# A change to a kernel

A Trainium2 kernel in Tile. Each change is traced through the code before it is run; then its result is given, and at the end why.

## The inputs

From the reference program:

~~~python
D_MODEL = 1024
BATCH = 1
SEQ = 1024
DEPTH = 2
N_META = 16
BLOCK = 128
META_PAD = BLOCK - N_META
RMS_EPS = 1e-6
NEG_INF = -1e30
LRU_WIDTH = D_MODEL // 2
LRU_HEADS = 8
LRU_BLOCK_W = LRU_WIDTH // LRU_HEADS
CONV_W = 4
LRU_C = 8.0
ATT_HEADS = 8
ATT_KV_HEADS = 2
ATT_HEAD_DIM = 64
WINDOW = 128
ROPE_THETA = 500000.0
ROT_DIM = ATT_HEAD_DIM // 4
Q_WIDTH = ATT_HEADS * ATT_HEAD_DIM
KV_WIDTH = ATT_KV_HEADS * ATT_HEAD_DIM
AB_IN_WIDTH = 2 * LRU_WIDTH + Q_WIDTH + 2 * KV_WIDTH
AB_OUT_WIDTH = LRU_WIDTH + Q_WIDTH
SPLIT_AB = (LRU_WIDTH, 2 * LRU_WIDTH, 2 * LRU_WIDTH + Q_WIDTH, 2 * LRU_WIDTH + Q_WIDTH + KV_WIDTH)
RET_HEADS = 4
RET_QK_DIM = D_MODEL // RET_HEADS
RET_V_DIM = 2 * D_MODEL // RET_HEADS
RET_THETA = 10000.0
RET_IN_WIDTH = 6 * D_MODEL
SPLIT_RET = (D_MODEL, 2 * D_MODEL, 4 * D_MODEL)
D_FF = -(-8 * D_MODEL // (3 * 256)) * 256
kernel_name = 'hybrid_rglru_swa_retention_block'
F32 = jnp.float32
~~~

The reference program's inputs, by name, type and shape:

~~~text
x: float32 [1, 1024, 1024]
meta_tokens: float32 [16, 1024]
mix_norm_ab: float32 [1, 1024]
ab_w_in: float32 [1, 1024, 1792]
lru_conv_w: float32 [1, 4, 512]
lru_conv_b: float32 [1, 512]
lru_w_a: float32 [1, 8, 64, 64]
lru_b_a: float32 [1, 8, 64]
lru_w_i: float32 [1, 8, 64, 64]
lru_b_i: float32 [1, 8, 64]
lru_lambda: float32 [1, 512]
q_norm: float32 [1, 64]
k_norm: float32 [1, 64]
attn_sinks: float32 [1, 8]
ab_w_out: float32 [1, 1024, 1024]
mix_norm_ret: float32 [1, 1024]
ret_w_in: float32 [1, 1024, 6144]
ret_w_out: float32 [1, 2048, 1024]
ffn_norm: float32 [2, 1024]
ffn_w_gu: float32 [2, 1024, 5632]
ffn_w_down: float32 [2, 2816, 1024]
~~~

## The kernel

This version passes the check below.

~~~python
from contextlib import ExitStack
import concourse.bass as bass
import concourse.tile as tile
from concourse import mybir
from concourse._compat import with_exitstack
F32 = mybir.dt.float32
F32R = mybir.dt.float32r
AF = mybir.ActivationFunctionType
ALU = mybir.AluOpType
AX = mybir.AxisListType
PSUM = bass.MemoryType.PSUM
P = 128
D = 1024
KD = 8
NM = 16
S = 1024
T = NM + S
HN = (528, 512)
H0 = (0, 528)
CH = ((0, 0, 264), (0, 264, 528), (1, 0, 512))
CHX = ((0, 16, 528), (1, 0, 512))
FT = 22
GROUPS = ((0, 1, 2, 3), (4, 5, 6, 7), (8, 9, 10, 11), (12, 13, 14, 15), (16, 17, 18, 19), (20, 21))
EPS = 1e-6
NH = 4
LOGG = tuple(1.0 - 2.0 ** (-5.0 - h) for h in range(NH))
W = 531
PK = {}
_o = 0
for _n, _w in (("g0", 8), ("g1", 8), ("g2", 8), ("g3", 8), ("cw", 16), ("cb", 4), ("ba", 4), ("bi", 4),
               ("lam", 4), ("sink", 8)):
    PK[_n] = _o
    _o += _w
NPK = _o
CK = {}
_o = 0
for _n, _w in (("ident", 128), ("ones", 128), ("kd", 4), ("kd0", 4), ("dq", 4), ("dq2", 4)):
    CK[_n] = _o
    _o += _w
NCK = _o
C0 = {}
_o = 0
for _n, _w in (("mask", 272), ("cos", 72), ("sin", 72), ("rep", 64), ("bm", 256)):
    C0[_n] = _o
    _o += _w
NC0 = _o
def block(b):
    if b == 0:
        return 0, 0, NM
    t = NM + P * (b - 1)
    return (0, t, P) if b <= 4 else (1, t - 528, P)
@with_exitstack
def tile_hybrid(ctx: ExitStack, tc, hT, wfm, wqkv, wo0, lruw, pk, qkg, ck, c0, ret_tab, ret_m,
                wgu0, wd0, wgu1, wd1, wr, wrv, wro, out):
    nc = tc.nc
    cp = ctx.enter_context(tc.tile_pool(name="cp", bufs=1))
    stg = ctx.enter_context(tc.tile_pool(name="stg", bufs=1))
    sl = ctx.enter_context(tc.tile_pool(name="sl", bufs=50))
    pp = ctx.enter_context(tc.tile_pool(name="pp", bufs=1, space=PSUM))
    uid = [0]
    def nm(s):
        uid[0] += 1
        return f"{s}{uid[0]}"
    def slot(s, dt=F32):
        return sl.tile([P, W], dt, tag="s", name=nm(s))
    def bank(tag="ax"):
        return pp.tile([P, 512], F32, tag=tag, bufs=5 if tag == "ps" else 3, name=nm(tag))
    pkt = cp.tile([P, NPK], F32, name="pkt")
    ckt = cp.tile([P, NCK], F32, name="ckt")
    mhalf = cp.tile([P, 16], F32, name="mhalf")
    nc.vector.memset(mhalf, -0.5)
    ident = ckt[:, CK["ident"]:CK["ident"] + P]
    ones = ckt[:, CK["ones"]:CK["ones"] + P]
    def par(n, i=0, w=1):
        return pkt[:, PK[n] + i:PK[n] + i + w]
    def cst(n, i=0, w=1):
        return ckt[:, CK[n] + i:CK[n] + i + w]
    def f32(ap):
        return ap.bitcast(F32)
    def unit(src, early=True, eng=nc.vector, pool=None):
        with tc.high_priority() if early else ExitStack():
            raw = stg.tile([P, 1024], F32, tag="raw", bufs=2, name=nm("raw"))
            nc.sync.dma_start(raw, src)
            hi = (pool or stg).tile([P, 1024], F32R, tag="hi", bufs=1 if pool else 3, name=nm("hi"))
            nc.scalar.copy(hi, raw)
            lo = (pool or stg).tile([P, 1024], F32R, tag="lo", bufs=1 if pool else 3, name=nm("lo"))
            eng.tensor_tensor(out=lo, in0=raw, in1=f32(hi), op=ALU.subtract)
        return hi, lo
    def mm3(ps, terms, first=True, last=True):
        n = len(terms)
        for i, ((ah, al), (bh, bl)) in enumerate(terms):
            nc.tensor.matmul(ps, ah, bh, start=first and i == 0, stop=False)
            nc.tensor.matmul(ps, ah, bl, start=False, stop=False)
            nc.tensor.matmul(ps, al, bh, start=False, stop=last and i == n - 1)
    def wterm(u, kk, m0, mw, stride):
        a = kk * stride + m0
        return u[0][:, a:a + mw], u[1][:, a:a + mw]
    def xterm(x, a, b):
        return x[0][:, a:b], x[1][:, a:b]
    def pow_mhalf(t, np_, n):
        nc.gpsimd.tensor_tensor(out=t, in0=t, in1=mhalf[:np_, :n], op=ALU.pow)
    rcols = {}
    def split(ht, kk, hf, gname):
        n = HN[hf]
        g = par(gname, kk)
        xh = slot("xh", F32R)
        nc.scalar.activation(xh[:, :n], ht[:, :n], AF.Copy, scale=g)
        xl = slot("xl", F32R)
        nc.vector.scalar_tensor_tensor(out=xl[:, :n], in0=ht[:, :n], scalar=g, in1=f32(xh[:, :n]),
                                       op0=ALU.mult, op1=ALU.subtract)
        return xh, xl
    def square(ht, kk, hf, acc, eng=nc.gpsimd):
        n = HN[hf]
        if kk == 0:
            nc.scalar.activation(acc[:, :n], ht[:, :n], AF.Square)
        else:
            sq = slot("sq")
            nc.scalar.activation(sq[:, :n], ht[:, :n], AF.Square)
            eng.tensor_tensor(out=acc[:, :n], in0=acc[:, :n], in1=sq[:, :n], op=ALU.add)
    def split_gain(ht, kk, hf, gname, acc):
        x = split(ht, kk, hf, gname)
        square(ht, kk, hf, acc)
        return x
    def stats(acc, hf, tag):
        blocks = range(0, 5) if hf == 0 else range(5, 9)
        rc = cp.tile([P, 9], F32, tag=f"rc{hf}", bufs=2, name=nm("rc"))
        big = [b for b in blocks if b > 0]
        ps = bank()
        for b in big:
            _, c, n = block(b)
            nc.tensor.matmul(ps[:, b:b + 1], acc[:, c:c + n], ones[:, 0:1], start=True, stop=True)
        nc.vector.tensor_scalar(rc[:, big[0]:big[-1] + 1], ps[:, big[0]:big[-1] + 1], 1.0 / D, EPS,
                                op0=ALU.mult, op1=ALU.add)
        pow_mhalf(rc[:, big[0]:big[-1] + 1], P, len(big))
        if hf == 0:
            ps = bank()
            nc.tensor.matmul(ps[:NM, 0:1], acc[:, 0:NM], ones[:, 0:1], start=True, stop=True)
            nc.vector.tensor_scalar(rc[:NM, 0:1], ps[:NM, 0:1], 1.0 / D, EPS, op0=ALU.mult, op1=ALU.add)
            pow_mhalf(rc[:NM, 0:1], NM, 1)
        R = sl.tile([P, W], F32, tag="R", bufs=3, name=nm("R"))
        ps = bank()
        for j, b in enumerate(big):
            dg = stg.tile([P, P], F32, tag="dg", bufs=2, name=nm("dg"))
            nc.vector.tensor_scalar(dg, ident, rc[:, b:b + 1], None, op0=ALU.mult)
            nc.tensor.matmul(ps[:, j * P:(j + 1) * P], ones, dg, start=True, stop=True)
        o = NM if hf == 0 else 0
        nc.scalar.copy(R[:, o:o + 512], ps)
        if hf == 0:
            dg = stg.tile([P, P], F32, tag="dg", bufs=2, name=nm("dg"))
            nc.vector.tensor_scalar(dg[:NM, :NM], ident[:NM, :NM], rc[:NM, 0:1], None, op0=ALU.mult)
            ps = bank()
            nc.tensor.matmul(ps[:, :NM], ones[:NM, :], dg[:NM, :NM], start=True, stop=True)
            nc.scalar.copy(R[:, 0:NM], ps[:, :NM])
        return rc, R
    def mul(out_, a, b, eng=None):
        (eng or nc.vector).tensor_tensor(out=out_, in0=a, in1=b, op=ALU.mult)
    def to_hilo(hi, lo, src):
        nc.scalar.copy(hi, src)
        nc.vector.tensor_tensor(out=lo, in0=src, in1=f32(hi), op=ALU.subtract)
    def load_h(kk, hf, eng):
        t = slot("h")
        eng.dma_start(t[:, :HN[hf]], hT[kk, :, H0[hf]:H0[hf] + HN[hf]])
        return t
    acc = [slot("acc0"), slot("acc1")]
    xn = [[None, None] for _ in range(KD)]
    R, rc = [None, None], [None, None]
    nc.sync.dma_start(pkt, pk)
    with tc.tile_pool(name="pre", bufs=1) as pre:
        def load_x(kk, hf):
            t = pre.tile([P, HN[hf]], F32, name=f"x{kk}_{hf}")
            nc.sync.dma_start(t, hT[kk, :, H0[hf]:H0[hf] + HN[hf]])
            return t
        xin = [[load_x(0, 0)], []]
        ux = [unit(wfm[0], False)]
        xin[0] += [load_x(kk, 0) for kk in range(1, KD)]
        nc.sync.dma_start(ckt, ck)
        ux.append(unit(wfm[1], False))
        xin[1] = [load_x(kk, 1) for kk in range(KD)]
        for hf in range(2):
            for kk in range(KD):
                xn[kk][hf] = split(xin[hf][kk], kk, hf, "g0")
            for kk in range(KD):
                square(xin[hf][kk], kk, hf, acc[hf], nc.vector)
            rc[hf], R[hf] = stats(acc[hf], hf, "m0")
    def proj(u, hf, c0, c1, stride=P, m0=0):
        ps = bank("ps")
        mm3(ps[:, :c1 - c0], [(wterm(u, kk, m0, P, stride), xterm(xn[kk][hf], c0, c1)) for kk in range(KD)])
        return ps[:, :c1 - c0]
    with tc.tile_pool(name="m0", bufs=1) as mp:
        c0t = mp.tile([P, NC0], F32, name="c0t")
        nc.scalar.dma_start(c0t, c0)
        qkgt = mp.tile([P, 128], F32, name="qkgt")
        nc.scalar.dma_start(qkgt, qkg)
        wa = slot("wa")
        wi = slot("wi")
        nc.gpsimd.dma_start(wa[:, :512], lruw[0])
        nc.gpsimd.dma_start(wi[:, :512], lruw[1])
        lctx, bctx = ExitStack(), ExitStack()
        cneg = mp.tile([P, 4], F32, name="cneg")
        cpos = mp.tile([P, 4], F32, name="cpos")
        la = lctx.enter_context(tc.tile_pool(name="la", bufs=1))
        def ltemp(s):
            return la.tile([P, 528], F32, tag="lt", bufs=9, name=nm(s))
        hl = [[None, None] for _ in range(4)]
        def rnn_in(*ms):
            us, xrs = {}, []
            for m in ms:
                us[m] = ux[m] if m < 2 else unit(wfm[m])
                xr = [slot("xr0"), slot("xr1")]
                nc.gpsimd.memset(xr[0][:, 0:3], 0.0)
                xrs.append(xr)
            for part in (CH[:2], CH[2:]) if len(ms) > 1 else (CH,):
                for m, xr in zip(ms, xrs):
                    for hf, a, b in part:
                        ps = proj(us[m], hf, a, b)
                        mul(xr[hf][:, 3 + a:3 + b], ps, R[hf][:, a:b])
            for xr in xrs:
                nc.gpsimd.tensor_copy(xr[1][:, 0:3], xr[0][:, 528:531])
            return xrs
        def recur(m, xr):
            xcs, rgs, igs, avs, mus = [], [], [], [], []
            for hf in range(2):
                n = HN[hf]
                x = xr[hf]
                xc = ltemp("xc")[:, :n]
                nc.vector.tensor_scalar(xc, x[:, 0:n], par("cw", m * 4), par("cb", m), op0=ALU.mult, op1=ALU.add)
                for j in range(1, 4):
                    nc.vector.scalar_tensor_tensor(out=xc, in0=x[:, j:j + n], scalar=par("cw", m * 4 + j), in1=xc,
                                                   op0=ALU.mult, op1=ALU.add)
                rg = ltemp("rg")[:, :n]
                hl[m][hf] = slot("hl")
                ig = hl[m][hf][:, :n]
                for dst, w_, b_ in ((rg, wa, "ba"), (ig, wi, "bi")):
                    for a, b in (((0, 264), (264, 528)) if hf == 0 else ((0, 512),)):
                        ps = bank()
                        nc.tensor.matmul(ps[:, :b - a], w_[:, m * P:(m + 1) * P], xc[:, a:b], start=True, stop=True)
                        nc.scalar.activation(dst[:, a:b], ps[:, :b - a], AF.Sigmoid, bias=par(b_, m))
                mul(ig, ig, xc, nc.gpsimd)
                rgs.append(rg)
                xcs.append(xc)
                igs.append(ig)
            for hf in range(2):
                n = HN[hf]
                av = ltemp("av")[:, :n]
                nc.scalar.activation(av, rgs[hf], AF.Exp, scale=cneg[:, m:m + 1])
                nc.scalar.activation(rgs[hf], rgs[hf], AF.Tanh, scale=cpos[:, m:m + 1])
                mu = xcs[hf]
                mul(mu, av, av, nc.gpsimd)
                nc.vector.scalar_tensor_tensor(out=mu, in0=mu, scalar=1.0, in1=rgs[hf], op0=ALU.add, op1=ALU.mult)
                avs.append(av)
                mus.append(mu)
            for hf in range(2):
                n = HN[hf]
                mu, ig = mus[hf], igs[hf]
                nc.scalar.activation(mu, mu, AF.Sqrt)
                if hf == 0:
                    nc.gpsimd.memset(mu[:, 0:1], 1.0)
                mul(ig, mu, ig, nc.gpsimd)
                init = 0.0 if hf == 0 else hl[m][0][:, 527:528]
                nc.vector.tensor_tensor_scan(ig, avs[hf], ig, init, op0=ALU.mult, op1=ALU.add)
        yr = [[None, None] for _ in range(4)]
        def gate_in(m):
            u = unit(wfm[4 + m])
            ts = [ltemp("gt"), ltemp("gt")]
            for hf, a, b in CH:
                ps = proj(u, hf, a, b)
                mul(ts[hf][:, a:b], ps, R[hf][:, a:b])
            for hf in range(2):
                n = HN[hf]
                nc.scalar.activation(ts[hf][:, :n], ts[hf][:, :n], AF.Gelu_apprx_tanh)
                mul(hl[m][hf][:, :n], ts[hf][:, :n], hl[m][hf][:, :n], nc.gpsimd)
        def gate_out(m):
            for hf in range(2):
                n = HN[hf]
                yr[m][hf] = (slot("yrh", F32R), slot("yrl", F32R))
                to_hilo(yr[m][hf][0][:, :n], yr[m][hf][1][:, :n], hl[m][hf][:, :n])
        xs = rnn_in(0, 1) + rnn_in(2) + rnn_in(3)
        lam = par("lam", 0, 4)
        ev = mp.tile([P, 4], F32, name="ev")
        t0 = mp.tile([P, 4], F32, name="t0")
        t1 = mp.tile([P, 4], F32, name="t1")
        t2 = mp.tile([P, 4], F32, name="t2")
        nc.vector.memset(ev, 2.718281828459045)
        nc.vector.tensor_scalar(t0, lam, -1.0, None, op0=ALU.mult)
        nc.vector.tensor_tensor(out=t1, in0=t0, in1=lam, op=ALU.min)
        nc.gpsimd.tensor_tensor(out=t1, in0=ev, in1=t1, op=ALU.pow)
        nc.vector.tensor_scalar(t2, t1, 2.0, None, op0=ALU.add)
        nc.vector.reciprocal(t2, t2)
        mul(t1, t1, t2)
        mul(t2, t1, t1)
        nc.vector.memset(cpos, 1.0 / 17)
        for j in (15, 13, 11, 9, 7, 5, 3, 1):
            mul(cpos, cpos, t2)
            nc.vector.tensor_scalar(cpos, cpos, 1.0 / j, None, op0=ALU.add)
        mul(cpos, cpos, t1)
        nc.vector.tensor_scalar(t0, t0, 0.0, None, op0=ALU.max)
        nc.vector.scalar_tensor_tensor(out=cpos, in0=cpos, scalar=2.0, in1=t0, op0=ALU.mult, op1=ALU.add)
        nc.vector.tensor_scalar(cneg, cpos, -8.0, None, op0=ALU.mult)
        nc.vector.tensor_scalar(cpos, cpos, 8.0, None, op0=ALU.mult)
        kTh = mp.tile([P, 8, 144], F32R, name="kTh")
        kTl = mp.tile([P, 8, 144], F32R, name="kTl")
        kTf = [t.rearrange("p b c -> p (b c)") for t in (kTh, kTl)]
        vt = mp.tile([P, 9, P], F32, name="vt")
        qT = [[slot("qT") for _ in range(2)] for _ in range(4)]
        def qk_norm(ps, b, n, nh):
            qs = mp.tile([P, 256], F32, tag="qs", bufs=6, name=nm("qs"))
            w_ = nh * 64
            r = rc[block(b)[0]][:n, b:b + 1]
            nc.scalar.activation(ps[:n, 256:256 + w_], ps[:n, :w_], AF.Square, scale=r)
            nc.scalar.activation(qs[:n, :w_], ps[:n, :w_], AF.Copy, scale=r)
            ss = mp.tile([P, 4], F32, tag="ss", bufs=4, name=nm("ss"))
            nc.vector.tensor_reduce(ss[:n, :nh], ps[:n, 256:256 + w_].rearrange("p (h d) -> p h d", d=64), axis=AX.X,
                                    op=ALU.add)
            nc.vector.tensor_scalar(ss[:n, :nh], ss[:n, :nh], 1.0 / 64, EPS, op0=ALU.mult, op1=ALU.add)
            pow_mhalf(ss[:n, :nh], n, nh)
            return qs, ss
        def qk_rope(b, n, nh, goff, qs, ss):
            q3 = qs[:n, :nh * 64].rearrange("p (h d) -> p h d", d=64)
            mul(q3, q3, ss[:n, :nh].unsqueeze(2).to_broadcast([n, nh, 64]))
            mul(q3, q3, qkgt[:n, goff:goff + 64].unsqueeze(1).to_broadcast([n, nh, 64]))
            c = c0t[:n, C0["cos"] + 8 * b:C0["cos"] + 8 * b + 8].unsqueeze(1).to_broadcast([n, nh, 8])
            s = c0t[:n, C0["sin"] + 8 * b:C0["sin"] + 8 * b + 8].unsqueeze(1).to_broadcast([n, nh, 8])
            rt = mp.tile([P, 4, 32], F32, tag="rt", bufs=2, name=nm("rt"))
            x1, x2 = q3[:, :, 0:8], q3[:, :, 8:16]
            mul(rt[:n, :nh, 0:8], x1, c)
            mul(rt[:n, :nh, 8:16], x2, s)
            mul(rt[:n, :nh, 16:24], x2, c)
            mul(rt[:n, :nh, 24:32], x1, s)
            nc.vector.tensor_tensor(out=x1, in0=rt[:n, :nh, 0:8], in1=rt[:n, :nh, 8:16], op=ALU.subtract)
            nc.vector.tensor_tensor(out=x2, in0=rt[:n, :nh, 16:24], in1=rt[:n, :nh, 24:32], op=ALU.add)
        def qk_transpose(grp, b, qs):
            hf, c, n = block(b)
            pt = bank()
            if grp == 2:
                nc.tensor.transpose(pt[:, :n], qs[:n, 0:P], ident[:n, :n])
                if b == 0:
                    to_hilo(kTh[:, :, 0:NM], kTl[:, :, 0:NM], pt[:, :NM].unsqueeze(1).to_broadcast([P, 8, NM]))
                else:
                    to_hilo(kTh[:, b - 1, NM:144], kTl[:, b - 1, NM:144], pt[:, :P])
            else:
                for j in range(2):
                    nc.tensor.transpose(pt[:, j * P:j * P + n], qs[:n, j * P:(j + 1) * P], ident[:n, :n])
                    nc.scalar.copy(qT[2 * grp + j][hf][:, c:c + n], pt[:, j * P:j * P + n])
        todo = []
        def qk_step(flush):
            if todo and (len(todo) > 1 or flush):
                k = -1 if flush else -2
                grp, b, n, qs, ss, done = todo[k]
                if not done:
                    qk_rope(b, n, 2 if grp == 2 else 4, 64 if grp == 2 else 0, qs, ss)
                    todo[k] = (grp, b, n, qs, ss, True)
            while todo and (len(todo) > 4 or flush):
                grp, b, n, qs, ss, _ = todo.pop(0)
                qk_transpose(grp, b, qs)
        recur(0, xs[0])
        for grp in (2, 0, 1):
            us = [unit(wqkv[grp, i], pool=mp if i else None) for i in range(2)]
            for b in range(9):
                hf, c, n = block(b)
                ps = bank("ps")
                mm3(ps[:n, :256], [(xterm(xn[kk][hf], c, c + n), wterm(us[kk // 4], kk % 4, 0, 256, 256))
                                   for kk in range(KD)])
                if grp == 2:
                    nc.scalar.activation(vt[:n, b, :], ps[:n, 128:256], AF.Copy, scale=rc[hf][:n, b:b + 1])
                todo.append((grp, b, n) + qk_norm(ps, b, n, 2 if grp == 2 else 4) + (False,))
                qk_step(False)
            m = (1, 2, 3)[(2, 0, 1).index(grp)]
            recur(m, xs[m])
        qk_step(True)
        for m in range(4):
            gate_in(m)
        for m in range(4):
            gate_out(m)
        lctx.close()
        bp = bctx.enter_context(tc.tile_pool(name="bp", bufs=1))
        nsk = mp.tile([P, 8], F32, name="nsk")
        nc.vector.tensor_scalar(nsk, par("sink", 0, 8), -1.0, None, op0=ALU.mult)
        vmb = []
        for g in range(2):
            ps = bank()
            nc.tensor.matmul(ps[:64, :64], c0t[:NM, C0["rep"]:C0["rep"] + 64], vt[:NM, 0, g * 64:(g + 1) * 64],
                             start=True, stop=True)
            v_ = mp.tile([64, 256], F32, name=f"vmb{g}")
            mul(v_.rearrange("p (h d) -> p h d", d=64), ps[:64, :64].unsqueeze(1).to_broadcast([64, 4, 64]),
                c0t[:64, C0["bm"]:C0["bm"] + 256].rearrange("p (h d) -> p h d", d=64))
            vmb.append(v_)
        ya = [[(slot("yah", F32R), slot("yal", F32R)) for _ in range(2)] for _ in range(4)]
        mask = c0t[:, C0["mask"]:C0["mask"] + 272]
        class Blk:
            pass
        def start_block(b):
            k = Blk()
            k.b = b
            k.hf, k.c, k.n = block(b)
            if b == 0:
                k.w0, k.w1, k.mk = 0, NM, mask[:NM, 144:160]
            elif b == 1:
                k.w0, k.w1, k.mk = 0, 144, mask[:, 128:272]
            else:
                k.w0 = (b - 2) * 144 + NM
                k.w1, k.mk = k.w0 + 272, mask
            k.segs = [0, 144] if b >= 2 else ([16] if b == 1 else [])
            k.mo = 128 if b >= 2 else 0
            k.den = bp.tile([P, 8], F32, tag="den", bufs=3, name=nm("den"))
            k.nmx = bp.tile([P, 8], F32, tag="nmx", bufs=3, name=nm("nmx"))
            k.p, k.sb, k.pm, k.pmT = {}, {}, {}, {}
            return k
        def queries(k):
            k.q = [bp.tile([P, 4, P], F32R, tag=t, bufs=2, name=nm(t)) for t in ("qh", "ql")]
            for i in range(4):
                s = qT[i][k.hf][:, k.c:k.c + k.n]
                nc.scalar.copy(k.q[0][:, i, :k.n], s)
                nc.gpsimd.tensor_tensor(out=k.q[1][:, i, :k.n], in0=s, in1=f32(k.q[0][:, i, :k.n]), op=ALU.subtract)
        def scores(k, g):
            n, wn = k.n, k.w1 - k.w0
            wm = 272 if k.b else wn
            gs = slice(g * 64, (g + 1) * 64)
            k.p[g] = bp.tile([P, 4, 272], F32, tag="p", bufs=3, name=nm("p"))
            for i in range(4):
                hd = g * 4 + i
                ps = bank("ps")
                mm3(ps[:n, :wm], [((k.q[0][gs, i, :n], k.q[1][gs, i, :n]), (kTf[0][gs, k.w0:k.w0 + wm],
                                                                           kTf[1][gs, k.w0:k.w0 + wm]))])
                sn = bp.tile([P, 272], F32, tag="sn", bufs=3, name=nm("sn"))
                nc.vector.tensor_tensor_reduce(sn[:n, :wn], ps[:n, :wn], k.mk, -0.125, nsk[:n, hd:hd + 1],
                                               ALU.add, ALU.min, k.nmx[:n, hd:hd + 1])
                nc.scalar.activation(k.p[g][:n, i, :wn], sn[:n, :wn], AF.Exp, bias=k.nmx[:n, hd:hd + 1], scale=-1.0,
                                     accum_out=k.den[:n, hd:hd + 1])
            k.pm[g] = bp.tile([P, 64], F32, tag="pm", bufs=2, name=nm("pm"))
            nc.gpsimd.tensor_copy(k.pm[g][:n].rearrange("p (h d) -> p h d", d=NM), k.p[g][:n, :, k.mo:k.mo + NM])
        def transposes(k, g):
            n = k.n
            k.sb[g] = []
            for off in k.segs:
                pt = bank()
                for i in range(4):
                    nc.tensor.transpose(pt[:, i * P:(i + 1) * P], k.p[g][:, i, off:off + P], ident)
                sb = slot("pT")[:, :512]
                (nc.scalar.copy if off else nc.vector.tensor_copy)(sb, pt)
                k.sb[g].append(sb)
            pt = bank()
            nc.tensor.transpose(pt[:64, :n], k.pm[g][:n], ident[:n, :n])
            k.pmT[g] = bp.tile([64, P], F32, tag="pmT", bufs=2, name=nm("pmT"))
            nc.vector.tensor_copy(k.pmT[g][:, :n], pt[:64, :n])
        def values(k, g):
            n, segs = k.n, k.sb[g]
            if g == 0:
                k.po = bank("ps")
            nc.tensor.matmul(k.po[:n, g * 256:(g + 1) * 256], k.pmT[g][:, :n], vmb[g], start=True, stop=not segs)
            for i in range(4):
                o = g * 256 + i * 64
                for j, sb in enumerate(segs):
                    nc.tensor.matmul(k.po[:n, o:o + 64], sb[:, i * P:(i + 1) * P],
                                     vt[:, k.b - len(segs) + 1 + j, g * 64:(g + 1) * 64],
                                     start=False, stop=i == 3 and j == len(segs) - 1)
            if g == 1:
                es = bp.tile([P, 8], F32, tag="es", bufs=2, name=nm("es"))
                nc.vector.tensor_tensor(out=es[:n], in0=k.nmx[:n], in1=nsk[:n], op=ALU.subtract)
                nc.scalar.activation(es[:n], es[:n], AF.Exp)
                nc.vector.tensor_tensor(out=k.den[:n], in0=k.den[:n], in1=es[:n], op=ALU.add)
                nc.vector.reciprocal(k.den[:n], k.den[:n])
                k.yt = slot("yt")[:, :512]
                mul(k.yt[:n].rearrange("p (h d) -> p h d", d=64), k.po[:n].rearrange("p (h d) -> p h d", d=64),
                    k.den[:n].unsqueeze(2).to_broadcast([n, 8, 64]))
        def finish(k):
            n, c = k.n, k.c
            pt = bank()
            for i in range(4):
                nc.tensor.transpose(pt[:, i * P:i * P + n], k.yt[:n, i * P:(i + 1) * P], ident[:n, :n])
            for i in range(4):
                to_hilo(ya[i][k.hf][0][:, c:c + n], ya[i][k.hf][1][:, c:c + n], pt[:, i * P:i * P + n])
        steps = []
        for b in range(9):
            k = start_block(b)
            steps += [(k, 0), (k, 1)]
        ns = len(steps)
        for i in range(ns + 4):
            if i == 0:
                queries(steps[0][0])
            if i % 2 == 1 and i + 1 < ns:
                queries(steps[i + 1][0])
            if i < ns:
                scores(*steps[i])
            if 0 <= i - 1 < ns:
                transposes(*steps[i - 1])
            if 0 <= i - 2 < ns:
                values(*steps[i - 2])
            if 0 <= i - 4 < ns and steps[i - 4][1] == 1:
                finish(steps[i - 4][0])
        bctx.close()
    y = yr + ya
    h = [[None, None] for _ in range(KD)]
    xn = [[None, None] for _ in range(KD)]
    acc = [slot("acc0"), slot("acc1")]
    for hf in range(2):
        for m in range(KD):
            u = unit(wo0[m])
            h[m][hf] = load_h(m, hf, nc.sync)
            for a, b in [(a, b) for f, a, b in CH if f == hf]:
                ps = bank("ps")[:, :b - a]
                mm3(ps, [(wterm(u, kk, 0, P, P), xterm(y[kk][hf], a, b)) for kk in range(KD)])
                nc.vector.tensor_tensor(out=h[m][hf][:, a:b], in0=ps, in1=h[m][hf][:, a:b], op=ALU.add)
            xn[m][hf] = split_gain(h[m][hf], m, hf, "g1", acc[hf])
        rc[hf], R[hf] = stats(acc[hf], hf, "f0")
    def ffn(wgu, wd, chunks, done):
        with tc.tile_pool(name=nm("ffn"), bufs=1) as fp:
            row = 0
            def hslot():
                return tuple(fp.tile([P, 528], F32R, tag="hid", bufs=17, name=nm("hid")) for _ in range(2))
            for grp in GROUPS:
                hid = {}
                for f in grp:
                    hid[f] = [hslot() for hf in range(2)]
                    ug = unit(wgu[f])
                    uu = unit(wgu[FT + f])
                    for hf, a, b in chunks:
                        n = b - a
                        ps = proj(ug, hf, a, b)
                        ta = fp.tile([P, 512], F32, tag="ta", bufs=3, name=nm("ta"))[:, :n]
                        mul(ta, ps, R[hf][:, a:b])
                        nc.scalar.activation(ta, ta, AF.Silu)
                        ps = proj(uu, hf, a, b)
                        tu = fp.tile([P, 512], F32, tag="tu", bufs=3, name=nm("tu"))[:, :n]
                        mul(tu, ps, R[hf][:, a:b])
                        mul(tu, tu, ta, nc.gpsimd)
                        to_hilo(hid[f][hf][0][:, a:b], hid[f][hf][1][:, a:b], tu)
                gw = len(grp)
                mw = 1024 // gw
                per = mw // P
                last = grp is GROUPS[-1]
                for hfs in ((0,), (1,)) if last else ((0, 1),):
                    for mu_ in range(gw):
                        u = unit(wd[row + mu_])
                        for j in range(per):
                            m = mu_ * per + j
                            for hf, a, b in chunks:
                                if hf not in hfs:
                                    continue
                                ps = bank("ps")[:, :b - a]
                                mm3(ps, [(wterm(u, i, j * P, P, mw), xterm(hid[f][hf], a, b))
                                         for i, f in enumerate(grp)])
                                nc.vector.tensor_tensor(out=h[m][hf][:, a:b], in0=ps, in1=h[m][hf][:, a:b],
                                                        op=ALU.add)
                            if last:
                                done(m, hfs[0])
                row += gw
    dr = ctx.enter_context(tc.tile_pool(name="dr", bufs=1, space=bass.MemoryType.DRAM))
    kept = {}
    def spill(m, hf):
        kept[m, hf] = dr.tile([P, HN[hf]], F32, name=f"keep{m}_{hf}")
        nc.sync.dma_start(kept[m, hf], h[m][hf][:, :HN[hf]])
    def unspill(m, hf):
        t = slot("h")
        nc.sync.dma_start(t[:, :HN[hf]], kept[m, hf])
        return t
    xn2 = [[None, None] for _ in range(KD)]
    acc2 = [None, None]
    def done0(m, hf):
        if hf:
            spill(m, 1)
            return
        if m == 0:
            acc2[0] = slot("acc0")
        xn2[m][0] = split_gain(h[m][0], m, 0, "g2", acc2[0])
    ffn(wgu0, wd0, CH, done0)
    xn = xn2
    rc[0], R[0] = stats(acc2[0], 0, "m1")
    xn3 = [[None, None] for _ in range(KD)]
    acc3 = [None, None]
    with tc.tile_pool(name="m1", bufs=1) as rp:
        rm = rp.tile([P, NH, P], F32, name="rm")
        nc.gpsimd.dma_start(rm, ret_m)
        st = [[rp.tile([P, 512], F32, name=f"S{hd}_{d}") for d in range(2)] for hd in range(NH)]
        for hf in range(2):
            n = HN[hf]
            q0 = NM if hf == 0 else 0
            cR, sR = slot("cR"), slot("sR")
            nc.gpsimd.dma_start(cR[:, :n], ret_tab[0, :, H0[hf]:H0[hf] + n])
            nc.gpsimd.dma_start(sR[:, :n], ret_tab[1, :, H0[hf]:H0[hf] + n])
            mul(cR[:, :n], cR[:, :n], R[hf][:, :n], nc.gpsimd)
            mul(sR[:, :n], sR[:, :n], R[hf][:, :n], nc.gpsimd)
            rng = [(a, b) for hh, a, b in CH if hh == hf]
            blocks = list(range(0, 5)) if hf == 0 else list(range(5, 9))
            def rotate(dst, base, hd, rngs):
                t = []
                lo, hi = rngs[0][0], rngs[-1][1]
                for d in range(2):
                    u = unit(wr[base + 2 * hd + d], eng=nc.gpsimd if d else nc.vector)
                    tc_, ts_ = slot("tc"), slot("ts")
                    for a, b in rngs:
                        ps = proj(u, hf, a, b)
                        mul(tc_[:, a:b], ps, cR[:, a:b])
                        mul(ts_[:, a:b], ps, sR[:, a:b])
                    t.append((tc_[:, lo:hi], ts_[:, lo:hi]))
                    if d == 0:
                        yield
                (c1, s1), (c2, s2) = t
                nc.gpsimd.tensor_tensor(out=dst[0][:, lo:hi], in0=c1, in1=s2, op=ALU.subtract)
                nc.gpsimd.tensor_tensor(out=dst[1][:, lo:hi], in0=c2, in1=s1, op=ALU.add)
                yield
            def keys(hd):
                dst = [slot("kf0"), slot("kf1")]
                return dst, rotate(dst, 8, hd, rng)
            kf, kgen = keys(0)
            for _ in kgen:
                pass
            for hd in range(NH):
                qf = [slot("qf0"), slot("qf1")]
                for _ in rotate(qf, 0, hd, [(q0, q0 + 512)]):
                    pass
                V = {b: (slot("Vh", F32R), slot("Vl", F32R)) for b in blocks}
                for cg in range(2):
                    cs = slice(cg * 256, (cg + 1) * 256)
                    pv = {}
                    for i in range(2):
                        u = unit(wrv[hd, cg, i], eng=nc.gpsimd if i else nc.vector)
                        for b in blocks:
                            _, c, bn = block(b)
                            if i == 0:
                                pv[b] = bank("ps")
                            mm3(pv[b][:bn, :256], [(xterm(xn[4 * i + kk][hf], c, c + bn), wterm(u, kk, 0, 256, 256))
                                                   for kk in range(4)], i == 0, i == 1)
                            if i == 1:
                                r = rc[hf][:bn, b:b + 1]
                                vh, vl = V[b][0][:bn, cs], V[b][1][:bn, cs]
                                nc.scalar.activation(vh, pv[b][:bn, :256], AF.Copy, scale=r)
                                nc.vector.scalar_tensor_tensor(out=vl, in0=pv[b][:bn, :256], scalar=r, in1=f32(vh),
                                                               op0=ALU.mult, op1=ALU.subtract)
                sg = rp.tile([P, 4, 512], F32, tag="sg", bufs=1, name=nm("sg"))
                am, kd, on, sp = {}, {}, {}, {}
                yh = rp.tile([P, 4, 512], F32R, tag="yh", bufs=1, name=nm("yh"))
                yl = rp.tile([P, 4, 512], F32R, tag="yl", bufs=1, name=nm("yl"))
                def gate(e):
                    u = unit(wr[16 + 4 * hd + e], eng=nc.gpsimd if e % 2 else nc.vector)
                    ps = proj(u, hf, q0, q0 + 512)
                    mul(sg[:, e, :], ps, R[hf][:, q0:q0 + 512])
                    nc.scalar.activation(sg[:, e, :], sg[:, e, :], AF.Silu)
                def split_state(d):
                    sh = rp.tile([P, 512], F32R, tag=f"sh{d}", bufs=1, name=nm("sh"))
                    so = rp.tile([P, 512], F32R, tag=f"so{d}", bufs=1, name=nm("so"))
                    to_hilo(sh, so, st[hd][d])
                    sp[d] = (sh, so)
                def first(b):
                    _, c, bn = block(b)
                    if b > 0:
                        ps = bank()
                        for d in range(2):
                            nc.tensor.matmul(ps[:, :P], kf[d][:, c:c + P], qf[d][:, c:c + P],
                                             start=d == 0, stop=d == 1)
                        a_ = rp.tile([P, P], F32, tag="am", bufs=1, name=nm("am"))
                        mul(a_, ps[:, :P], rm[:, hd, :])
                        qs, ams = [], None
                        for j, s in enumerate((qf[0][:, c:c + P], qf[1][:, c:c + P], a_)):
                            xh = rp.tile([P, P], F32R, tag=f"fh{j}", bufs=2, name=nm("fh"))
                            xl = rp.tile([P, P], F32R, tag=f"fl{j}", bufs=2, name=nm("fl"))
                            nc.scalar.copy(xh, s)
                            nc.gpsimd.tensor_tensor(out=xl, in0=s, in1=f32(xh), op=ALU.subtract)
                            qs.append((xh, xl))
                        am[b] = qs
                    if b < 8:
                        ps = bank()
                        for d in range(2):
                            nc.tensor.transpose(ps[:bn, d * P:(d + 1) * P], kf[d][:, c:c + bn], ident)
                        s = cst("kd" if b else "kd0", hd)[:bn]
                        xh = rp.tile([P, 256], F32R, tag="kh", bufs=2, name=nm("kh"))
                        xl = rp.tile([P, 256], F32R, tag="kl", bufs=2, name=nm("kl"))
                        nc.scalar.activation(xh[:bn], ps[:bn, :256], AF.Copy, scale=s)
                        nc.vector.scalar_tensor_tensor(out=xl[:bn], in0=ps[:bn, :256], scalar=s, in1=f32(xh[:bn]),
                                                       op0=ALU.mult, op1=ALU.subtract)
                        kd[b] = (xh, xl)
                def second(b):
                    _, c, bn = block(b)
                    v = (V[b][0][:bn, :512], V[b][1][:bn, :512])
                    if b > 0:
                        pu = bank()
                        mm3(pu, [(am[b][2], v), (am[b][0], sp[0]), (am[b][1], sp[1])])
                        ss = rp.tile([P, 1], F32, tag="ss", bufs=2, name=nm("ss"))
                        on[b] = slot("on")[:, :512]
                        nc.scalar.activation(on[b], pu, AF.Square, accum_out=ss)
                        nc.vector.tensor_scalar(ss, ss, cst("dq2", hd), EPS, op0=ALU.mult, op1=ALU.add)
                        pow_mhalf(ss, P, 1)
                        mul(ss, ss, cst("dq", hd))
                        nc.scalar.activation(on[b], pu, AF.Copy, scale=ss)
                    if b < 8:
                        for d in range(2):
                            ps = bank()
                            mm3(ps, [((kd[b][0][:bn, d * P:(d + 1) * P], kd[b][1][:bn, d * P:(d + 1) * P]), v)])
                            if b == 0:
                                nc.scalar.copy(st[hd][d], ps)
                            else:
                                nc.vector.scalar_tensor_tensor(out=st[hd][d], in0=st[hd][d],
                                                               scalar=float(LOGG[hd] ** P), in1=ps,
                                                               op0=ALU.mult, op1=ALU.add)
                            if b != blocks[-1]:
                                split_state(d)
                def third(b):
                    _, c, _n = block(b)
                    ps = bank()
                    for e in range(4):
                        nc.tensor.transpose(ps[:, e * P:(e + 1) * P], on[b][:, e * P:(e + 1) * P], ident)
                    yc = slice(c - q0, c - q0 + P)
                    yt = slot("yt")[:, :512].rearrange("p (e t) -> p e t", t=P)
                    mul(yt, ps.rearrange("p (e t) -> p e t", t=P), sg[:, :, yc])
                    nc.scalar.copy(yh[:, :, yc], yt)
                    nc.gpsimd.tensor_tensor(out=yl[:, :, yc], in0=yt, in1=f32(yh[:, :, yc]), op=ALU.subtract)
                fill = [(lambda e=e: gate(e)) for e in range(4)]
                if hd < NH - 1:
                    kf2, kgen = keys(hd + 1)
                    fill += [lambda: next(kgen), lambda: next(kgen)]
                skip = 2 if hf == 0 and hd == NH - 1 else (1 if hd == NH - 1 else 0)
                if hf == 1:
                    for d in range(2):
                        split_state(d)
                first(blocks[0])
                for i, b in enumerate(blocks):
                    if not (hd == NH - 1 and (i == len(blocks) - 1 or i + 1 < skip)):
                        fill.pop(0)()
                    second(b)
                    if i + 1 < len(blocks):
                        first(blocks[i + 1])
                if len(fill) > 1 or hd == NH - 1:
                    fill.pop(0)()
                for b in blocks[-4:]:
                    third(b)
                for f in fill:
                    f()
                if hd < NH - 1:
                    kf = kf2
                elif hf == 0:
                    acc2[1] = slot("acc1")
                    for kk in range(KD):
                        h[kk][1] = unspill(kk, 1)
                        xn[kk][1] = split_gain(h[kk][1], kk, 1, "g2", acc2[1])
                else:
                    acc3[0] = slot("acc0")
                    for kk in range(KD):
                        h[kk][0] = unspill(kk, 0)
                        xn3[kk][0] = split_gain(h[kk][0], kk, 0, "g3", acc3[0])
                    acc3[1] = slot("acc1")
                for u_ in range(4):
                    u = unit(wro[hd, u_], eng=nc.gpsimd if u_ % 2 else nc.vector)
                    for j in range(2):
                        m = 2 * u_ + j
                        ps = bank("ps")
                        mm3(ps, [(wterm(u, e, j * P, P, 256), (yh[:, e, :], yl[:, e, :])) for e in range(4)])
                        nc.vector.tensor_tensor(out=h[m][hf][:, q0:q0 + 512], in0=ps, in1=h[m][hf][:, q0:q0 + 512],
                                                op=ALU.add)
                        if hd == NH - 1 and hf == 0:
                            spill(m, 0)
                        if hd == NH - 1 and hf == 1:
                            xn3[m][1] = split_gain(h[m][1], m, 1, "g3", acc3[1])
            if hf == 0:
                rc[1], R[1] = stats(acc2[1], 1, "m1")
    xn = xn3
    for hf in range(2):
        rc[hf], R[hf] = stats(acc3[hf], hf, "f1")
    def done1(m, hf):
        o = NM if hf == 0 else 0
        nc.sync.dma_start(out[m, :, hf * 512:(hf + 1) * 512], h[m][hf][:, o:o + 512])
    ffn(wgu1, wd1, CHX, done1)
def _constants():
    import numpy as np
    f = np.float32
    ck = np.zeros((P, NCK), f)
    ck[:, CK["ident"]:CK["ident"] + P] = np.eye(P)
    ck[:, CK["ones"]:CK["ones"] + P] = 1.0
    idx = np.arange(P, dtype=np.float64)
    rm = np.zeros((P, NH, P), f)
    for h, g in enumerate(LOGG):
        ck[:, CK["kd"] + h] = g ** (P - 1.0 - idx) / 16.0
        ck[:NM, CK["kd0"] + h] = g ** (NM - 1.0 - idx[:NM]) / 16.0
        ck[:, CK["dq"] + h] = g ** (idx + 1.0)
        ck[:, CK["dq2"] + h] = g ** (2.0 * (idx + 1.0)) / 512.0
        rm[:, h, :] = np.where(idx[:, None] <= idx[None, :], (g ** -(idx + 1.0) / 16.0)[:, None], 0.0)
    def table(rot, theta):
        half = rot // 2
        inv = np.power(f(theta), -np.arange(half, dtype=f) / f(half)).astype(f)
        ang = (np.arange(T, dtype=f)[:, None] * inv[None, :]).astype(f)
        return np.cos(ang.astype(np.float64)).astype(f), np.sin(ang.astype(np.float64)).astype(f)
    ac, as_ = table(16, 500000.0)
    c0 = np.zeros((P, NC0), f)
    i = np.arange(P)[:, None]
    j = np.arange(P)[None, :]
    neg = f(-8e30)
    c0[:, 0:128] = np.where(j > i, f(0), neg)
    c0[:, 144:272] = np.where(j <= i, f(0), neg)
    for b in range(9):
        n = NM if b == 0 else P
        t0 = 0 if b == 0 else NM + P * (b - 1)
        c0[:n, C0["cos"] + 8 * b:C0["cos"] + 8 * b + 8] = ac[t0:t0 + n]
        c0[:n, C0["sin"] + 8 * b:C0["sin"] + 8 * b + 8] = as_[t0:t0 + n]
    for h in range(4):
        for k in range(NM):
            c0[k, C0["rep"] + h * NM + k] = 1.0
        c0[h * NM:(h + 1) * NM, C0["bm"] + h * 64:C0["bm"] + (h + 1) * 64] = 1.0
    rc, rs = table(256, 10000.0)
    return ck, c0, np.ascontiguousarray(np.stack([rc.T, rs.T])), rm
def _layout(inp):
    import numpy as np
    a = {k: np.asarray(v) for k, v in inp.items()}
    ac = np.ascontiguousarray
    def fm(w):
        k, m = w.shape
        return ac(w.reshape(k // P, P, m // P, P).transpose(2, 1, 0, 3).reshape(m // P, P, -1))
    def tm(w):
        k, m = w.shape
        return ac(w.reshape(2, 4, P, m // 256, 256).transpose(3, 0, 2, 1, 4).reshape(m // 256, 2, P, 1024))
    def down(w):
        rows = []
        for g in GROUPS:
            n = len(g)
            mw = 1024 // n
            blk = w[g[0] * P:(g[-1] + 1) * P].reshape(n, P, n, mw).transpose(2, 1, 0, 3)
            rows.append(blk.reshape(n, P, 1024))
        return ac(np.concatenate(rows))
    def cols(v):
        return v.reshape(-1, P).T
    hT = ac(np.concatenate([a["meta_tokens"], a["x"][0]]).T.reshape(KD, P, T))
    win = a["ab_w_in"][0]
    perm = np.concatenate([np.arange(64) + 64 * h for h in (0, 4, 1, 5, 2, 6, 3, 7)])
    wqkv = tm(np.concatenate([win[:, 1024:1536][:, perm], win[:, 1536:1792]], axis=1))
    lruw = np.zeros((2, P, 4, P), win.dtype)
    for i, n in enumerate(("lru_w_a", "lru_w_i")):
        w = a[n][0]
        for h in range(8):
            o = (h % 2) * 64
            lruw[i, o:o + 64, h // 2, o:o + 64] = w[h]
    pk = np.concatenate([cols(a["mix_norm_ab"][0]), cols(a["ffn_norm"][0]), cols(a["mix_norm_ret"][0]),
                         cols(a["ffn_norm"][1]),
                         a["lru_conv_w"][0].reshape(4, 4, P).transpose(2, 1, 0).reshape(P, 16),
                         cols(a["lru_conv_b"][0]), cols(a["lru_b_a"][0].reshape(-1)),
                         cols(a["lru_b_i"][0].reshape(-1)), cols(a["lru_lambda"][0]),
                         np.broadcast_to(a["attn_sinks"][0], (P, 8))], axis=1)
    qkg = np.concatenate([np.broadcast_to(a["q_norm"][0], (P, 64)), np.broadcast_to(a["k_norm"][0], (P, 64))], axis=1)
    ck, c0, rt, rm = _constants()
    wr = a["ret_w_in"][0]
    wv = wr[:, 2048:4096]
    wro = a["ret_w_out"][0].reshape(NH, 4, P, 4, 256).transpose(0, 3, 2, 1, 4).reshape(NH, 4, P, 1024)
    return {
        "hT": hT, "wfm": fm(win[:, :1024]), "wqkv": wqkv, "wo0": fm(a["ab_w_out"][0]),
        "lruw": lruw.reshape(2, P, 512), "pk": ac(pk), "qkg": ac(qkg), "ck": ck, "c0": c0,
        "ret_tab": rt, "ret_m": rm,
        "wgu0": fm(a["ffn_w_gu"][0]), "wd0": down(a["ffn_w_down"][0]),
        "wgu1": fm(a["ffn_w_gu"][1]), "wd1": down(a["ffn_w_down"][1]),
        "wr": fm(np.concatenate([wr[:, :2048], wr[:, 4096:]], axis=1)),
        "wrv": tm(wv).reshape(NH, 2, 2, P, 1024), "wro": ac(wro),
    }
_INS = ["hT", "wfm", "wqkv", "wo0", "lruw", "pk", "qkg", "ck", "c0", "ret_tab", "ret_m",
        "wgu0", "wd0", "wgu1", "wd1", "wr", "wrv", "wro"]
def kernel(**inputs):
    import numpy as _np
    import concourse.bacc as _bacc
    from concourse.bass_utils import run_bass_kernel_spmd as _run
    nc = _bacc.Bacc("TRN2", target_bir_lowering=False, num_devices=1)
    lay = _layout(inputs)
    arrays, args = {}, []
    for name in _INS:
        a = _np.ascontiguousarray(lay[name])
        arrays[f"in_{name}_dram"] = a
        args.append(nc.dram_tensor(f"in_{name}_dram", a.shape, mybir.dt.from_np(a.dtype), kind="ExternalInput").ap())
    args.append(nc.dram_tensor("out_0_dram", (KD, P, S), F32, kind="ExternalOutput").ap())
    with tile.TileContext(nc) as tc:
        tile_hybrid(tc, *args)
    r = _run(nc, [arrays], core_ids=[0])
    o = r.results[0]["out_0_dram"]
    return _np.ascontiguousarray(_np.asarray(o).reshape(D, S).T)[None]
~~~

## The check

Each version is built for the chip and then run in the instruction-level simulator with its race detector on. The run must end, and the outputs must be finite and agree with the reference within bounds. A version can fail by a data race, a semaphore race, a deadlock, NaN or inf, wrong values, a read of memory that it has not written, or a refusal by the build. The simulator fills memory that was never written with NaN and refuses most reads of bytes that still belong to an earlier tile. Tile gives a tile its slot at its first write; tiles of one tag take their slots in the order in which the code first writes them, while other ready work may be reordered; a deadlock over slots is found when the kernel is built.

## Change 1, to the kernel above

~~~diff
--- before.py
+++ after.py
@@ -64,7 +64,7 @@
     def slot(s, dt=F32):
         return sl.tile([P, W], dt, tag="s", name=nm(s))
     def bank(tag="ax"):
-        return pp.tile([P, 512], F32, tag=tag, bufs=5 if tag == "ps" else 3, name=nm(tag))
+        return pp.tile([P, 512], F32, tag=tag, bufs=4, name=nm(tag))
     pkt = cp.tile([P, NPK], F32, name="pkt")
     ckt = cp.tile([P, NCK], F32, name="ckt")
     mhalf = cp.tile([P, 16], F32, name="mhalf")
@@ -617,7 +617,7 @@
                         for b in blocks:
                             _, c, bn = block(b)
                             if i == 0:
-                                pv[b] = bank("ps")
+                                pv[b] = bank("ps" if b else "ax")
                             mm3(pv[b][:bn, :256], [(xterm(xn[4 * i + kk][hf], c, c + bn), wterm(u, kk, 0, 256, 256))
                                                    for kk in range(4)], i == 0, i == 1)
                             if i == 1:
@@ -702,7 +702,8 @@
                     yt = slot("yt")[:, :512].rearrange("p (e t) -> p e t", t=P)
                     mul(yt, ps.rearrange("p (e t) -> p e t", t=P), sg[:, :, yc])
                     nc.scalar.copy(yh[:, :, yc], yt)
-                    nc.gpsimd.tensor_tensor(out=yl[:, :, yc], in0=yt, in1=f32(yh[:, :, yc]), op=ALU.subtract)
+                    eng = nc.vector if b % 2 else nc.gpsimd
+                    eng.tensor_tensor(out=yl[:, :, yc], in0=yt, in1=f32(yh[:, :, yc]), op=ALU.subtract)
                 fill = [(lambda e=e: gate(e)) for e in range(4)]
                 if hd < NH - 1:
                     kf2, kgen = keys(hd + 1)
~~~

### Trace

1. Hunk 1: `bank` gets `bufs=4` for both tags, so "ps" goes from 5 slots to 4 and "ax" from 3 to 4. Hunk 2: in the retention value loop, `pv[b]` takes tag "ax" for b = 0 and "ps" otherwise. Hunk 3: in `third`, the subtraction into `yl` runs on the vector engine for odd b and on gpsimd for even b.

2. PSUM space. A tile `[P, 512]` of F32 is 2048 bytes per partition, one bank. Before: 5 + 3 = 8 banks. Now: 4 + 4 = 8 banks, 16384 bytes, exactly the 8 × 2 KiB the Trainium skill's PSUM page gives. It fits with nothing over.

3. Value loop, hf = 0: `blocks` is 0..4. At i = 0 five accumulators open before any closes, since evacuation sits under `if i == 1`. Do five fit? b = 0 takes one "ax" slot and b = 1..4 take all four "ps" slots. At i = 1 each receives its last four terms and is read by `nc.scalar.activation(vh, ...)` and the vector subtraction, then is free. At cg = 1 the first write of pv[1] needs a "ps" slot from cg = 0; its readers come earlier in the code and depend on no cg = 1 tile. hf = 1: `blocks` is 5..8, all nonzero, four in "ps". Exactly full and never more.

4. Could another tile sit inside that window? Between the two i passes only `unit` is called, which uses SBUF. Before it, the `rotate` projections end in `mul(tc_...)` and `mul(ts_...)`, and the previous head's wro banks end in an add into `h`. After it, `gate`, `first` and the next keys are later in tag order. For "ax", the previous head's `third` banks come earlier and need `on`, `sg`, `ident` and a slot for `yt`; none needs the new pv[0].

5. Accumulation of pv[0] in its new slot: `mm3(..., i == 0, i == 1)` starts at i = 0, kk = 0 and continues without start at i = 1. The start clears the bits of its own bank over the quadrant of the 16 rows written; no other tile shares that bank meanwhile. Reads are `[:bn, :256]` with bn = 16, all written.

6. Attention holds `k.po` in "ps" from `values(k, 0)` to `values(k, 1)`. At i = 2 po of block 0 is first written after the scores of step 2. At i = 3 four score banks come, then `values` of (b0, g1) closes po. That makes five "ps" tiles where four slots exist. Is there a cycle? The first three score tiles use the other slots; each is freed by its own `tensor_tensor_reduce`, so the fourth can reuse one of them.

7. Suppose instead the fourth score tile were tied to po's slot. Then it would need `values(b0, g1)` to finish. That needs `pmT[1]` (and, for later blocks, `sb`) from the transposes of step i-2, made a step earlier, plus `den` and `nmx` of that older block. `yt` follows in tag "s" only the `pT` of step i-1, whose scores are complete. None needs the blocked score tile, and ready work may pass it. The last trips, i = 18 to 21, have no scores at all. No cycle in either reading.

8. Other "ps" users: `proj` callers, wqkv, wo0, the down projection and wro each open one bank and evacuate it before the next is demanded; `qk_norm` writes columns 256 on of the same bank and keeps only `qs` and `ss`. "ax" users gained a slot.

9. Hunk 3: vector `tensor_tensor` with `in0=yt`, `in1=f32(yh[...])`, out `yl` in F32R. All three lie in SBUF and start at partition 0, so the two inputs share a quadrant. `to_hilo` issues the same operand kinds on the vector engine. The view shapes stay [128, 4, 128]. `eng` is local to `third` and assigned on the line before.

10. `blocks[-4:]` gives b = 1..4 or 5..8, so columns 0..511 of `yl` are all written, by alternating engines on disjoint columns. `yt` and `yh` are read across engines under tracked dependencies; the wro matmuls wait on both writers, and the next head's writes to the single `yl` slot wait for those matmuls. The arithmetic is the same fp32 subtraction.

11. Weighing. The riskiest place is the five open value accumulators with four "ps" slots, closed by `bank("ps" if b else "ax")`; next is po beside the scores, closed by the independence in step 7. No fault remains, so the forecast is that the build and the run succeed with unchanged values.

Verdict before the run: it passes the check (chance of passing: 93 in 100).

### Result

The version deadlocked.

~~~text
DeadlockException: Deadlock detected!
Tile sq839_4554 (needed by I-4555, InstActivation from kernel.py::118) is waiting for a slot of tag 's' of pool 'sl' (bufs=50); all of that tag's slots are held by acc1734_3869, h738_3876, h746_3941, h755_4008, h764_4075, h773_4142, h782_4209, h791_4276, h800_4343, h820_4442, h827_4481, h835_4522, xh741_3930, xh749_3995, xh758_4062, xh767_4129, xh776_4196, xh785_4263, xh794_4330, xh803_4397, xh822_4470, xh829_4509, xh837_4550, xl742_3932, xl750_3997, xl759_4064, xl768_4131, xl777_4198, xl786_4265, xl795_4332, xl804_4399, xl823_4472, xl830_4511, xl838_4552, yah371_2577, yah375_2581, yah379_2585 [cut]
Tile ps876_4729 (needed by I-4730, InstMatmult from kernel.py::92) is waiting for a slot of tag 'ps' of pool 'pp' (bufs=4); all of that tag's slots are held by ps844_4565, ps852_4606, ps860_4647, ps868_4688.
Tile hi916_4986 (needed by I-4987, InstTensorCopy from kernel.py::85) is waiting for a slot of tag 'hi' of pool 'stg' (bufs=3); all of that tag's slots are held by hi873_4723, hi894_4796, hi897_4802.
Tile raw937_5174 (needed by I-5175, InstDMACopy from kernel.py::83) is waiting for a slot of tag 'raw' of pool 'stg' (bufs=2); all of that tag's slots are held by raw915_4984, raw918_4990.
If the tiles on a line above must be live at the same time, raise bufs= for their tag or give some of them another tag.
  line 863, in kernel: with tile.TileContext(nc) as tc:
~~~

## Trying a fix

The message puts the stall in the wo0 loop at hf = 1. Tag "s" shows acc1734, eleven h, eleven xh and eleven xl tiles, 34 in all, then three yah before the cut; the rest are likely the other y tiles of hf = 1, which number 16 in all, making 50. The square at m = 2 wants a 51st, sq839. The y slots free only once the matmuls of m = 3 to 7 have run. Four of those fill "ps" (ps844, ps852, ps860, ps868), each waiting to be added to an h tile queued behind sq839; m = 7 wants ps876. Five slots held all five sums; `bufs=4` in `bank` removed one. A fifth bank is needed here: "ax" has four, and giving it only m = 7 keeps the 4/4 split.

~~~diff
--- before.py
+++ after.py
@@ -498,5 +498,5 @@
             h[m][hf] = load_h(m, hf, nc.sync)
             for a, b in [(a, b) for f, a, b in CH if f == hf]:
-                ps = bank("ps")[:, :b - a]
+                ps = bank("ax" if m == KD - 1 else "ps")[:, :b - a]
                 mm3(ps, [(wterm(u, kk, 0, P, P), xterm(y[kk][hf], a, b)) for kk in range(KD)])
                 nc.vector.tensor_tensor(out=h[m][hf][:, a:b], in0=ps, in1=h[m][hf][:, a:b], op=ALU.add)
~~~

At hf = 1, m = 3 to 6 hold the four "ps" slots and m = 7 goes to "ax", so the last reads of y finish and 16 "s" slots return. At hf = 0, m = 7 takes two of four "ax" slots, ahead of `stats`. The closest later count is the last `sq` of xn3: 51 tiles, but `stats(acc3[0], ...)` needs no "s" slot and frees one. PSUM stays at eight banks. The main risk is a miscount in retention. Chance of passing: 89 in 100.

The patched version passed the check.

The run confirms that a fifth bank for the wo0 sums removes the stall; the patched version was not run on a chip. The y tiles counted beyond the cut were a guess, backed by the code. The patch cures the fault, keeps every hunk and gives up only one tag's use for m = 7. wo0 still relies on matmuls running ahead. No run tested hunk 2 or 3 alone.

## Why change 1 failed

Tile makes first writes within a tag in code order, so a tile that finds the tag full holds back every later tile of it. A bank whose emptying add needs such a later tile stays full. The matmuls can still run ahead, but only as far as banks remain. In wo0 at `hf` = 1 the `bufs=5` of "ps" matched the five single-chunk sums left and so protected these lines.

On a chip. The build stops while the instructions are being ordered, so no program exists and nothing reaches a chip.

The trace in hindsight. Step 8 went wrong: "wo0, the down projection and wro each open one bank and evacuate it before the next is demanded". For wo0 the evacuation is `in1=h[m][hf][:, a:b]`, and `h` comes from `load_h`, which calls `slot`, one of 50. That demand was never counted. Step 11's "No fault remains" rests on this and is false too.

By code order, the h of m = 7 at `hf` = 1 would want 16 h, 30 xn, 16 y and an acc live together: 63 tiles. So the passing kernel had to run matmuls ahead of their adds.

At `hf` = 0 the same happens with less need. "s" fills at the `xh` of m = 5, whose `h` is already held, so only m = 6 and 7 wait, with two chunks each: four banks, which still fit.

Step 2 checked only that 4 + 4 banks fit. The five-accumulator count in step 3 and the attention argument in steps 6 and 7 do not meet this place, and the message names nothing there. The patched version keeps the 4 + 4 split that step 2 checked and passes.

To carry over. When a change lowers a PSUM tag's `bufs`, check for each user whether the instruction that empties the bank needs a slot of another full tag, and count how many banks must fill before the matmuls free that tag.
